# A change to a kernel

A Trainium2 kernel in Tile. Each change is traced through the code before it is run; then its result is given, and at the end why.

## The inputs

From the reference program:

~~~python
D_MODEL = 1024
BATCH = 1
SEQ = 2048
DEPTH = 1
CHUNK = 64
MIX_WIDTH = D_MODEL
POOL_WIDTH = MIX_WIDTH // 2
POOL_WINDOWS = (2, 4, 8, 16)
POOL_GROUPS = len(POOL_WINDOWS)
POOL_GROUP_DIM = POOL_WIDTH // POOL_GROUPS
DN_WIDTH = MIX_WIDTH - POOL_WIDTH
DN_HEADS = 4
DN_HEAD_DIM = DN_WIDTH // DN_HEADS
CONV_K = 4
IN_COLS = POOL_WIDTH + 4 * DN_WIDTH + 2 * DN_HEADS
MEM_LEN = 256
XA_HEADS = 4
XA_HEAD_DIM = D_MODEL // XA_HEADS
D_FF = 4 * D_MODEL
EPS = 1e-6
kernel_name = "hymba_pool_gdn_memxattn_layer"
_drawn_inputs = setup_inputs
def setup_inputs(seed: int = 0) -> dict:
    key = jax.random.key(seed)
    ks = jax.random.split(key, 24)
    def nrm(k, shape, scale):
        return jax.random.normal(k, shape, jnp.float32) * scale
    def gain(k, shape):
        return 1.0 + 0.05 * jax.random.normal(k, shape, jnp.float32)
    L = DEPTH
    return {
        "x": nrm(ks[0], (BATCH, SEQ, D_MODEL), 1.0),
        "mem": nrm(ks[1], (BATCH, MEM_LEN, D_MODEL), 1.0),
        "norm_mix_g": gain(ks[2], (L, D_MODEL)),
        "w_in": nrm(ks[3], (L, D_MODEL, IN_COLS), D_MODEL ** -0.5),
        "w_pool": nrm(ks[4], (L, POOL_GROUPS, POOL_GROUP_DIM, POOL_GROUP_DIM), POOL_GROUP_DIM ** -0.5),
        "pool_scale": gain(ks[5], (L, POOL_WIDTH)),
        "conv_w": nrm(ks[6], (L, CONV_K, 3 * DN_WIDTH), CONV_K ** -0.5),
        "a_log": jnp.log(jax.random.uniform(ks[7], (L, DN_HEADS), jnp.float32, 1.0, 16.0)),
        "dt_bias": 0.5 + 0.1 * jax.random.normal(ks[8], (L, DN_HEADS), jnp.float32),
        "dn_out_norm_g": gain(ks[9], (L, DN_HEAD_DIM)),
        "w_out": nrm(ks[10], (L, MIX_WIDTH, D_MODEL), MIX_WIDTH ** -0.5),
        "norm_xattn_g": gain(ks[11], (L, D_MODEL)),
        "mem_norm_g": gain(ks[12], (L, D_MODEL)),
        "w_xq": nrm(ks[13], (L, D_MODEL, D_MODEL), D_MODEL ** -0.5),
        "w_xk": nrm(ks[14], (L, D_MODEL, D_MODEL), D_MODEL ** -0.5),
        "w_xv": nrm(ks[15], (L, D_MODEL, D_MODEL), D_MODEL ** -0.5),
        "w_xo": nrm(ks[16], (L, D_MODEL, D_MODEL), D_MODEL ** -0.5),
        "norm_mlp_g": gain(ks[17], (L, D_MODEL)),
        "w_up": nrm(ks[18], (L, D_MODEL, D_FF), D_MODEL ** -0.5),
        "w_down": nrm(ks[19], (L, D_FF, D_MODEL), D_FF ** -0.5),
        "final_norm_g": gain(ks[20], (D_MODEL,)),
    }
def setup_inputs(seed=0):
    import zlib
    import numpy as np
    out = dict(_drawn_inputs(seed))
    spreads = {}
    factors = {'dt_bias': 8.0,
     'dn_out_norm_g': 3.243,
     'norm_xattn_g': 8.0,
     'mem_norm_g': 8.0,
     'norm_mlp_g': 6.526}
    for name, (base, spread) in spreads.items():
        noise = np.random.default_rng([zlib.crc32(name.encode()), seed]).standard_normal(out[name].shape)
        drawn = base * np.exp(spread * noise) if base else spread * noise
        out[name] = __import__('jax').numpy.asarray(drawn.astype(out[name].dtype))
    for name, factor in factors.items():
        out[name] = (out[name] * factor).astype(out[name].dtype)
    return out
~~~

## The kernel

This version passes the check below. Parts that the changes do not touch are left out, as marked.

~~~python
from contextlib import ExitStack
import concourse.bass as bass
import concourse.tile as tile
from concourse import bass_utils, mybir
from concourse.masks import make_identity
from concourse._compat import with_exitstack
F32 = mybir.dt.float32
F32R = mybir.dt.float32r
BF16 = mybir.dt.bfloat16
AF = mybir.ActivationFunctionType
ALU = mybir.AluOpType
P = 128
S = 2048
D = 1024
DFF = 4096
MEM = 256
H = 4
TB = 512
NB = S // TB
NT = TB // P
KC = D // P
EPS = 1e-6
WINDOWS = (2, 4, 8, 16)
C_U, C_Q, C_K, C_V, C_Z = 0, 512, 1024, 1536, 2048
SW = 1056
G1, K1, K2, Q1, V1, HN, VO, TS, ND, PD = 3, 3, 2, 4, 5, (17, 17, 17, 16), 4, 0, 3, 1
@with_exitstack
def hymba_layer(ctx: ExitStack, tc: tile.TileContext, x, mem, norm_mix_g, w_in, w_pool, pool_scale, conv_w,
# ... lines 29 to 35 left out
    wp = ctx.enter_context(tc.tile_pool(name="wp", bufs=3))
    sm = ctx.enter_context(tc.tile_pool(name="sm", bufs=2))
    dram = ctx.enter_context(tc.tile_pool(name="dram", bufs=1, space=bass.MemoryType.DRAM))
    ps_acc = ctx.enter_context(tc.tile_pool(name="ps_acc", bufs=4, space=bass.MemoryType.PSUM))
    ps_tr = ctx.enter_context(tc.tile_pool(name="ps_tr", bufs=2, space=bass.MemoryType.PSUM))
    ps_dl = ctx.enter_context(tc.tile_pool(name="ps_dl", bufs=2, space=bass.MemoryType.PSUM))
    yT_d = [dram.tile([D, TB], F32, tag=f"yT_d{i}", name=f"yT_d{i}") for i in range(NB)]
    wop_d = dram.tile([TB, D], F32, tag="wop_d", name="wop_d")
    wqk_d = dram.tile([D, D], F32, tag="wqk_d", name="wqk_d")
    vwo_d = dram.tile([D, D], F32, tag="vwo_d", name="vwo_d")
    kTm_d = dram.tile([D, MEM], F32, tag="kTm_d", name="kTm_d")
    vTm_d = dram.tile([D, MEM], F32, tag="vTm_d", name="vTm_d")
    NS = NB // 2
# ... lines 49 to 55 stand in the diff
    def acc_tile(nm):
        return ps_acc.tile([P, 512], F32, tag="acc", name=nm)
    def tr_tile(nm):
        return ps_tr.tile([P, 512], F32, tag="tr", name=nm)
    def dl_tile(nm):
        return ps_dl.tile([P, 512], F32, tag="dl", name=nm)
    ident = const.tile([P, P], F32, tag="ident", name="ident")
    make_identity(nc, ident)
    ones = const.tile([P, P], F32, tag="ones", name="ones")
    nc.vector.memset(ones, 1.0)
    mhalf = const.tile([P, 16], F32, tag="mhalf", name="mhalf")
    nc.vector.memset(mhalf, -0.5)
    def wsplit(src, a, n, nm):
        raw = wp.tile([P, SW], F32, tag="w32", name=f"ws_{nm}")[:, :a * n]
        nc.sync.dma_start(raw.rearrange("p (a n) -> p a n", a=a), src)
        hi = wp.tile([P, SW], F32R, tag="whi", name=f"wh_{nm}")[:, :a * n]
        lo = wp.tile([P, SW], F32R, tag="wlo", name=f"wl_{nm}")[:, :a * n]
        split_ps(hi, lo, raw)
        return hi.rearrange("p (a n) -> p a n", a=a), lo.rearrange("p (a n) -> p a n", a=a)
    def split_ps(hi, lo, ps, gain=None):
        if gain is None:
            nc.scalar.copy(hi, ps)
            nc.vector.tensor_tensor(lo, ps, hi.bitcast(F32), ALU.subtract)
        else:
            nc.scalar.activation(hi, ps, AF.Copy, scale=gain)
            nc.vector.scalar_tensor_tensor(lo, ps, gain, hi.bitcast(F32), ALU.mult, ALU.subtract)
    def mm3(ps, lh, ll, rh, rl, first, last):
        nc.tensor.matmul(ps, lhsT=lh, rhs=rh, start=first, stop=False)
        nc.tensor.matmul(ps, lhsT=lh, rhs=rl, start=False, stop=False)
        nc.tensor.matmul(ps, lhsT=ll, rhs=rh, start=False, stop=last)
    def powmh(dst, src, add):
        nc.scalar.activation(dst, src, AF.Copy, bias=add)
        nc.gpsimd.tensor_tensor(dst, dst, mhalf[:, :dst.shape[-1]], ALU.pow)
    def rms_scale(dst, src, nm):
        ss = sm.tile([P, 1], F32, tag="ss", name=f"ss_{nm}", bufs=4)
        nc.scalar.activation(dst, src, AF.Square, scale=1.0 / 32, accum_out=ss)
        rs = sm.tile([P, 1], F32, tag="rs", name=f"rs_{nm}", bufs=4)
        powmh(rs, ss, EPS)
        return rs
# ... lines 95 to 99 left out
    cvp = rctx.enter_context(tc.tile_pool(name="cvp", bufs=2, side="right"))
    def quad(w, kh, nh):
        return w[kh * TB:(kh + 1) * TB, nh * TB:(nh + 1) * TB]
    def y_mat(key):
        if key in ("s", "v"):
            return wqk_d if key == "s" else vwo_d
        i = int(key[1])
        return n3_d[i] if key[0] == "n" else w_down[i * D:(i + 1) * D, :]
    def y_half(key, kh):
        if key == "o":
            return wop_d if kh == 0 else w_out[TB:D, :]
# ... lines 111 to 117 stand in the diff
        def fetch(u):
            c, h = units[u]
            t_ = alloc(f"cb_{key}_{u}")
            v = t_.rearrange("p (b a n) -> p b a n", b=2, a=2)
# ... lines 122 to 132 stand in the diff
            v = t_.rearrange("p (j n) -> p j n", j=4)
            y11, y12, y21, y22 = v[:, 0], v[:, 1], v[:, 2], v[:, 3]
            eng.tensor_tensor(y11, y12, y11, ALU.subtract)
            eng.tensor_tensor(y12, y22, y12, ALU.subtract)
            eng.tensor_tensor(y22, y22, y11, ALU.subtract)
            eng.tensor_tensor(y21, y21, y22, ALU.subtract)
            nc.gpsimd.dma_start(place(sums_d[key]), v)
            yield
    with ExitStack() as actx:
        dp = actx.enter_context(tc.tile_pool(name="dp", bufs=1))
        d2 = actx.enter_context(tc.tile_pool(name="d2", bufs=2))
        sma = actx.enter_context(tc.tile_pool(name="sma", bufs=2))
        def transposed_operand(src_tiles, ntok, gain, nm):
            res = []
            per = 512 // ntok
            for d0 in range(0, KC, per):
                hi = hp.tile([P, 512], F32R, tag="hhi", name=f"hhi_{nm}_{d0}")
                lo = hp.tile([P, 512], F32R, tag="hlo", name=f"hlo_{nm}_{d0}")
                for dd in range(per):
                    d = d0 + dd
                    pt = tr_tile(f"ptr_{nm}_{d}")
                    for t, st in enumerate(src_tiles):
                        nc.tensor.transpose(pt[:, t * P:(t + 1) * P], st[:, d * P:(d + 1) * P], ident)
                    sl = slice(dd * ntok, (dd + 1) * ntok)
                    split_ps(hi[:, sl], lo[:, sl], pt[:, :ntok], gain[:, d:d + 1])
                    res.append((hi[:, sl], lo[:, sl]))
# ... lines 159 to 166 left out
        def dense(gen):
# ... lines 168 to 174 left out
        def x_load(b):
            bk = Blk()
            bk.xts = []
            for t in range(NT):
                xt = xp.tile([P, D], F32, tag="xt", name=f"xt_{b}_{t}")
                nc.sync.dma_start(xt, x[b * TB + t * P:b * TB + (t + 1) * P, :])
                jk = d2.tile([P, D], BF16, tag="jk", name=f"jk_{b}_{t}", bufs=1)
                rs = rms_scale(jk, xt, f"x{b}_{t}")
                nc.vector.tensor_scalar_mul(xt, xt, rs)
                bk.xts.append(xt)
# ... lines 185 to 195 left out
        nc.gpsimd.affine_select(out=inc4, in_=inc4, pattern=[[0, H], [1, P]], base=0, channel_multiplier=-1,
                                compare_op=ALU.is_ge, fill=0.0)
        gt = dp.tile([P, P], F32, tag="gt", name="gt")
        nc.gpsimd.memset(gt, 1.0)
        nc.gpsimd.affine_select(out=gt, in_=gt, pattern=[[-1, P]], base=-1, channel_multiplier=1,
                                compare_op=ALU.is_ge, fill=0.0)
# ... lines 202 to 238 left out
        def proj_tm(b, bk, c0, n, done):
# ... lines 240 to 243 left out
            for t in range(NT):
# ... lines 245 to 249 left out
                done(t, ps)
                yield
        def proj_cm(b, bk, c0, done):
            for cc in range(0, 512, 256):
                ws = [wsplit(w_in_v[:, 4 * i:4 * i + 4, c0 + cc:c0 + cc + 256], 4, 256, f"in{b}_{c0 + cc}_{i}")
                      for i in range(2)]
                for c in range(2):
# ... lines 257 to 263 left out
                    done(cc // P + c, ps)
                    yield
        def gates(b, bk):
            ba = bk.ba
            bb, aa = ba[:, :, 0:4], ba[:, :, 4:8]
            nc.vector.tensor_tensor(aa, aa, dtb.unsqueeze(1).broadcast_to([P, NT, H]), ALU.add)
            ab = sma.tile([P, NT, 8], F32, tag="ab", name=f"ab_{b}")
            nc.vector.scalar_tensor_tensor(ab, ba, -1.0, ba, ALU.mult, ALU.max)
# ... lines 272 to 277 left out
            nc.vector.reciprocal(den, den)
            beta = sma.tile([P, NT, H], F32, tag="beta", name=f"beta_{b}")
            nc.vector.tensor_tensor(beta, mnb, den, ALU.mult)
            nc.scalar.activation(ab, ab, AF.Ln, bias=1.0)
            gg = sma.tile([P, NT, H], F32, tag="gg", name=f"gg_{b}")
            nc.vector.scalar_tensor_tensor(gg, aa, 0.0, ab[:, :, 4:8], ALU.max, ALU.add)
            nc.vector.tensor_tensor(gg, gg, nega.unsqueeze(1).broadcast_to([P, NT, H]), ALU.mult)
            lnb = sma.tile([P, NT, H], F32, tag="lnb", name=f"lnb_{b}")
            nc.vector.scalar_tensor_tensor(lnb, bb, 0.0, ab[:, :, 0:4], ALU.min, ALU.subtract)
            bk.at = at = [dp.tile([P, H, P], F32, tag=f"at{t}", name=f"at{t}_{b}") for t in range(NT)]
            gs = [sma.tile([P, NT, H], F32R, tag=f"gs{i}", name=f"gs{i}_{b}", bufs=1) for i in range(2)]
            nc.scalar.copy(gs[0], gg)
            nc.vector.tensor_tensor(gs[1], gg, gs[0].bitcast(F32), ALU.subtract)
            def masked(t):
                res = []
                for i, tag in enumerate(("gm", "hx")):
                    m_ = d2.tile([P, H, P], F32R, tag=tag, name=f"gm{i}_{b}_{t}")
                    nc.gpsimd.tensor_tensor(m_, inc4, gs[i].bitcast(F32)[:, t, :].unsqueeze(2).broadcast_to([P, H, P]),
                                            ALU.mult)
                    res.append(m_)
# ... lines 298 to 311 left out
            nc.vector.tensor_tensor(bk.kds, tail, beta, ALU.mult)
            bk.gates = True
            for t in range(NT):
# ... lines 315 to 317 left out
                if t + 2 < NT:
                    ms_.append(masked(t + 2))
                for h in range(H):
                    nc.scalar.activation(at[t][:, h, :], pd[:, h * P:(h + 1) * P], AF.Exp, bias=lnb[:, t, h:h + 1])
                nc.gpsimd.tensor_tensor(at[t], at[t], inc4, ALU.mult)
                yield
            bk.decay = True
        def conv_silu(b, ps, ch, dst):
            raw = cvp.tile([P, 527], F32, tag="raw", name=f"raw_{b}_{ch}")
            nc.gpsimd.tensor_copy(raw[:, 0:3], halo[:, ch, :])
            nc.scalar.copy(raw[:, 3:515], ps)
            if b < NB - 1:
                nc.gpsimd.tensor_copy(halo[:, ch, :], raw[:, 512:515])
            ac = cvp.tile([P, 527], F32, tag="cac", name=f"cac_{b}_{ch}")
            a5 = ac[:, :512]
            nc.vector.tensor_scalar_mul(a5, raw[:, 0:512], g_cv[:, 0, ch:ch + 1])
            for j in range(1, 4):
                nc.vector.scalar_tensor_tensor(a5, raw[:, j:j + 512], g_cv[:, j, ch:ch + 1], a5, ALU.mult, ALU.add)
# ... lines 336 to 341 left out
        def sumsq(pt, nm):
            ss = sma.tile([P, NT], F32, tag="sq4", name=f"sq4_{nm}", bufs=6)
            for t in range(NT):
                jk = d2.tile([P, P], BF16, tag="jq", name=f"jq_{nm}_{t}")
                nc.scalar.activation(jk, pt[:, t * P:(t + 1) * P], AF.Square, accum_out=ss[:, t:t + 1])
            return ss
        def k_head(b, bk, h, ps):
# ... lines 349 to 352 left out
            ss = sumsq(pt, f"k{b}_{h}")
            rk = sma.tile([P, NT], F32, tag="rk", name=f"rk_{b}_{h}", bufs=4)
            powmh(rk, ss, EPS)
            kd = bk.kd
            nc.vector.tensor_tensor(kd[:, h], pt.rearrange("p (t c) -> p t c", t=NT),
                                    rk.unsqueeze(2).broadcast_to([P, NT, P]), ALU.mult)
# ... lines 359 to 362 left out
            nc.scalar.copy(bk.kT[:, h, :], pk)
            bk.nk += 1
            while not hasattr(bk, "gates"):
                yield
            nc.gpsimd.tensor_tensor(kd[:, h], kd[:, h], bk.kds[:, :, h:h + 1].broadcast_to([P, NT, P]), ALU.mult)
        def q_head(b, bk, h, ps):
# ... lines 369 to 371 left out
            ss = sumsq(pt, f"q{b}_{h}")
            nc.gpsimd.tensor_scalar(bk.sq[:, :, h], ss, float(P), float(P) * EPS, ALU.mult, ALU.add)
            bk.nq += 1
        def v_head(b, bk, h, ps):
# ... lines 376 to 379 left out
            nc.scalar.copy(bk.vv[:, h], pt.rearrange("p (t c) -> p t c", t=NT))
            bk.nv += 1
        def inverse(b, bk):
            while bk.nk < H or not hasattr(bk, "decay"):
                yield
            yield
            UT = bk.UT = dp.tile([P, 16, P], F32, tag="UT", name=f"UT_{b}")
            for t in range(NT):
# ... lines 388 to 391 left out
                nc.vector.tensor_tensor(UT[:, 4 * t:4 * t + 4, :], pu.rearrange("p (h c) -> p h c", h=H), bk.at[t],
                                        ALU.mult)
            ub = dp.tile([64, 32, 32], F32, tag="ub", name=f"ub_{b}")
            dU = dram.tile([4, 16, 32, 32], F32, tag="dU", name=f"dU_{b}", bufs=2)
            for q4 in range(4):
                sl = slice(32 * q4, 32 * q4 + 32)
                nc.scalar.dma_start(dU[q4].rearrange("m r c -> r m c"), UT[sl, :, sl])
# ... lines 399 to 403 left out
            with tc.high_priority():
                for i in range(31, 0, -1):
                    w = 32 - i
                    tv = tb[:, :i * w].rearrange("p (r c) -> p r c", r=i)
                    nc.vector.tensor_tensor(tv, ub[:, 0:i, i:i + 1].broadcast_to([64, i, w]),
                                            xb[:, i:i + 1, i:32].broadcast_to([64, i, w]), ALU.mult)
                    nc.vector.tensor_tensor(xb[:, 0:i, i:32], xb[:, 0:i, i:32], tv, ALU.subtract)
            dX = dram.tile([4, 16, 32, 32], F32, tag="dX", name=f"dX_{b}", bufs=2)
            nc.scalar.dma_start(dX.rearrange("q m r c -> (q m) r c"), xb)
            for q4 in range(4):
                sl = slice(32 * q4, 32 * q4 + 32)
                nc.scalar.dma_start(Dm[sl, :, sl], dX[q4].rearrange("m r c -> r m c"))
            yield from hold(HN[b])
            threads.append(horner(b, bk, (0, 2)))
            threads.append(horner(b, bk, (1, 3)))
        def horner(b, bk, ts):
            UT = bk.UT
            for t in ts:
# ... lines 422 to 435 left out
                cur = Dm[:, m4, :]
                for it in range(3):
# ... lines 438 to 447 left out
                    cur = nx
# ... lines 449 to 462 left out
        def chain(b, bk):
            while not (hasattr(bk, "qk") and bk.nv == H):
                yield
            vv, kT, qT, kd, at, UT = bk.vv, bk.kT, bk.qT, bk.kd, bk.at, bk.UT
            for t in range(NT):
# ... lines 468 to 471 left out
                if not fst:
# ... lines 473 to 484 left out
                    nc.vector.tensor_tensor(oq, p2.rearrange("p (h c) -> p h c", h=H),
                                            bk.gam[:, t, :].unsqueeze(2).broadcast_to([P, H, P]), ALU.mult)
# ... lines 487 to 492 left out
                nc.scalar.copy(wv, p3.rearrange("p (h c) -> p h c", h=H))
                yield
                if not (b == NB - 1 and t == NT - 1):
# ... lines 496 to 501 left out
                    else:
                        for h in range(H):
                            nc.vector.scalar_tensor_tensor(Sst[:, h, :], Sst[:, h, :], bk.tot[:, t, h:h + 1],
                                                           p5[:, h * P:(h + 1) * P], ALU.mult, ALU.add)
                p4 = (dl_tile if b == NB - 1 else acc_tile)(f"p4_{b}_{t}")
                for h in range(H):
                    nc.tensor.matmul(p4[:, h * P:(h + 1) * P], lhsT=at[t][:, h, :], rhs=wv[:, h, :],
# ... lines 509 to 512 left out
                else:
                    nc.vector.tensor_tensor(ov, p4.rearrange("p (h c) -> p h c", h=H), oq, ALU.add)
                threads.append(y_tile(b, bk, t))
                yield
        def y_tile(b, bk, t):
# ... lines 518 to 524 left out
            nc.gpsimd.tensor_tensor(s2, sq[:, t, :], sq[:, t, :], ALU.mult)
            nc.gpsimd.tensor_tensor(s2, s2, ms, ALU.mult)
            nc.gpsimd.tensor_scalar(s2, s2, 1.0 / P, EPS, ALU.mult, ALU.add)
            nc.gpsimd.tensor_tensor(s2, s2, mhalf[:, :H], ALU.pow)
            nc.gpsimd.tensor_tensor(s2, s2, sq[:, t, :], ALU.mult)
            while bk.nz < NT:
                yield
            nc.gpsimd.tensor_tensor(zt[t], zt[t], s2.unsqueeze(2).broadcast_to([P, H, P]), ALU.mult)
            nc.vector.tensor_tensor(zt[t], zt[t], ov, ALU.mult)
# ... lines 534 to 540 left out
            nc.scalar.dma_start(yT_d[b][TB:D, t * P:(t + 1) * P].rearrange("(h p) s -> p h s", p=P), yst)
        def pool_group(b, g, ps):
            w = WINDOWS[g]
            raw = cvp.tile([P, 527], F32, tag="raw", name=f"rawu_{b}_{g}")
            nc.gpsimd.tensor_copy(raw[:, 0:15], uhalo[:, g, :])
            nc.scalar.copy(raw[:, 15:527], ps)
            if b < NB - 1:
                nc.gpsimd.tensor_copy(uhalo[:, g, :], raw[:, 512:527])
            cur, sh, off = raw, 1, 0
            while sh < w:
                nxt = cvp.tile([P, 527], F32, tag="cac" if sh in (1, 4) else "sT", name=f"pl_{b}_{g}_{sh}")
                off += sh
                nc.gpsimd.tensor_tensor(nxt[:, off:527], cur[:, off:527], cur[:, off - sh:527 - sh], ALU.add)
                cur, sh = nxt, sh * 2
            po = cvp.tile([P, 527], F32, tag="cac", name=f"po_{b}_{g}")
            nc.vector.scalar_tensor_tensor(po[:, 0:512], cur[:, 15:527], 1.0 / w, raw[:, 15:527],
                                           ALU.mult, ALU.subtract)
            if b == 0:
                nc.vector.tensor_tensor(po[:, 0:w], cur[:, 15:15 + w], invc[:, 0:w], ALU.mult)
                nc.vector.tensor_tensor(po[:, 0:w], po[:, 0:w], raw[:, 15:15 + w], ALU.subtract)
# ... lines 561 to 565 left out
        def w_pool_out():
# ... lines 567 to 574 left out
            nxt = transposed(0)
            yield
            for g in range(4):
                wpT = nxt
                if g < 3:
                    nxt = transposed(g + 1)
                for hf in range(2):
                    wo = ht(f"wo_{g}_{hf}")
                    nc.sync.dma_start(wo, w_out[g * P:(g + 1) * P, hf * 512:(hf + 1) * 512])
                    wn = ht(f"wn_{g}_{hf}")
                    pw = acc_tile(f"pw_{g}_{hf}")
                    nc.tensor.matmul(pw, lhsT=wpT, rhs=wo, start=True, stop=True)
                    nc.scalar.copy(wn, pw)
                    nc.scalar.dma_start(wop_d[g * P:(g + 1) * P, hf * 512:(hf + 1) * 512], wn)
                yield
        def mem_proj(wsrc, dst, nm):
            mts = []
            for t in range(2):
                ss = sma.tile([P, 2], F32, tag="ss2", name=f"ss2_{nm}_{t}")
                halves = []
                for i in range(2):
# ... lines 596 to 598 left out
                    nc.scalar.activation(jk, mt, AF.Square, scale=1.0 / 32, accum_out=ss[:, i:i + 1])
                    halves.append(mt)
                rs = sma.tile([P, 1], F32, tag="rs", name=f"rsm_{nm}_{t}", bufs=4)
                nc.gpsimd.tensor_tensor(rs, ss[:, 0:1], ss[:, 1:2], ALU.add)
                powmh(rs, rs, EPS)
                for mt in halves:
                    nc.vector.tensor_scalar_mul(mt, mt, rs)
                mts.append(halves)
            yield
            mT = []
            for d0 in range(0, KC, 2):
                hi = hp.tile([P, 512], F32R, tag="hhi", name=f"mhi_{nm}_{d0}")
                lo = hp.tile([P, 512], F32R, tag="hlo", name=f"mlo_{nm}_{d0}")
                for dd in range(2):
# ... lines 613 to 617 left out
                    sl = slice(dd * MEM, (dd + 1) * MEM)
                    split_ps(hi[:, sl], lo[:, sl], pt[:, :MEM], g_mem[:, d:d + 1])
                    mT.append((hi[:, sl], lo[:, sl]))
# ... lines 621 to 623 left out
            for cc in range(0, D, 256):
                ws = [wsplit(wv_[:, 4 * i:4 * i + 4, cc:cc + 256], 4, 256, f"{nm}_{cc}_{i}") for i in range(2)]
                og = ht(f"{nm}og_{cc}")
                for c in range(2):
# ... lines 628 to 632 left out
                    nc.scalar.copy(og[:, c * MEM:(c + 1) * MEM], ps[:, :MEM])
                    yield
                nc.scalar.dma_start(dv_[:, cc // P:cc // P + 2, :], og.rearrange("p (k m) -> p k m", k=2))
        def mem_load(src, nm):
            sv = src.rearrange("(k p) m -> p k m", p=P)
            res = []
            for i in range(4):
                raw = ht(f"{nm}st_{i}")
                nc.sync.dma_start(raw.rearrange("p (k m) -> p k m", k=2), sv[:, 2 * i:2 * i + 2, :])
                hi = hp.tile([P, 512], F32R, tag="hhi", name=f"{nm}hi_{i}")
                lo = hp.tile([P, 512], F32R, tag="hlo", name=f"{nm}lo_{i}")
                split_ps(hi, lo, raw)
                res += [(hi[:, c * MEM:(c + 1) * MEM], lo[:, c * MEM:(c + 1) * MEM]) for c in range(2)]
            return res
        def mem_qk():
# ... lines 648 to 650 left out
            def prep(h):
                qs = []
                for i in range(4):
                    q_ = ht(f"wq_{h}_{i}").rearrange("p (k e) -> p k e", k=2)
                    nc.sync.dma_start(q_, wq_v[:, 2 * i:2 * i + 2, h * 256:(h + 1) * 256])
                    qs.append(q_)
                wqT = []
                for e in range(2):
                    hi = wp.tile([P, SW], F32R, tag="whi", name=f"wqh_{h}_{e}")
                    lo = wp.tile([P, SW], F32R, tag="wlo", name=f"wql_{h}_{e}")
                    for i in range(2):
# ... lines 662 to 665 left out
                        split_ps(hi[:, i * 512:(i + 1) * 512], lo[:, i * 512:(i + 1) * 512], pt)
                    wqT.append((hi, lo))
                return wqT
            for h in range(H):
                wqT = prep(h)
                yield
                for k in range(KC):
# ... lines 673 to 679 left out
                    nc.scalar.copy(og[:, k % 2, :], ps[:, :MEM])
# ... lines 681 to 684 left out
        def mem_vo():
            vTm = mem_load(vTm_d, "lv")
            for h in range(H):
                ws = [wsplit(w_xo[(2 * h + e) * P:(2 * h + e + 1) * P, :].unsqueeze(1), 1, D, f"xo_{h}_{e}")
                      for e in range(2)]
                for mc in range(2):
                    for hf in range(2):
# ... lines 692 to 698 left out
                        nc.scalar.copy(og, ps)
# ... lines 700 to 707 left out
        def sums_out():
            for c in range(4):
                ys = [ht(f"so_{c}_{i}") for i in range(4)]
                for i, y_ in enumerate(ys):
                    nc.sync.dma_start(y_, y_quad("o", i // 2, i % 2)[c * P:(c + 1) * P, :])
                y11, y12, y21, y22 = ys
                nc.gpsimd.tensor_tensor(y11, y12, y11, ALU.subtract)
                nc.gpsimd.tensor_tensor(y12, y22, y12, ALU.subtract)
                nc.gpsimd.tensor_tensor(y22, y22, y11, ALU.subtract)
                nc.gpsimd.tensor_tensor(y21, y21, y22, ALU.subtract)
                for i, y_ in enumerate(ys):
                    nc.gpsimd.dma_start(sums_d["o"][i, c // 2, :, c % 2 * TB:(c % 2 + 1) * TB], y_)
                yield
        for b in range(NB):
            bk = nxt_blk
            bk.nk = bk.nq = bk.nv = bk.nz = 0
            bk.T = set()
# ... lines 725 to 735 left out
            dense(proj_tm(b, bk, C_Z + 256, 264, z2_done))
            threads.append(gates(b, bk))
            bk.kT = dp.tile([P, H, TB], F32, tag="kT", name=f"kT_{b}")
            bk.kd = dp.tile([P, H, NT, P], F32, tag="kd", name=f"kd_{b}")
            dense(proj_cm(b, bk, C_K, lambda h, ps: threads.append(k_head(b, bk, h, ps))))
            threads.append(inverse(b, bk))
            bk.qT = dp.tile([P, H, TB], F32, tag="qT", name=f"qT_{b}")
            bk.sq = sma.tile([P, NT, H], F32, tag="sq", name=f"sq_{b}")
            dense(proj_cm(b, bk, C_Q, lambda h, ps: threads.append(q_head(b, bk, h, ps))))
            threads.append(qk(b, bk))
            bk.vv = dp.tile([P, H, NT, P], F32, tag="vv", name=f"vv_{b}")
            dense(proj_cm(b, bk, C_V, lambda h, ps: threads.append(v_head(b, bk, h, ps))))
            threads.append(chain(b, bk))
            dense(proj_cm(b, bk, C_U, lambda g, ps: pool_group(b, g, ps)))
            dense(proj_tm(b, bk, C_Z, 256, z1_done))
            if b + 1 < NB:
                nxt_blk = x_load(b + 1)
            if b == 0:
                dense(mem_proj(w_xk, kTm_d, "xk"))
                dense(w_pool_out())
            elif b == 1:
                dense(beside(mem_proj(w_xv, vTm_d, "xv"), sums_out()))
            elif b == 2:
                dense(mem_qk())
            else:
                while any(th.gi_code.co_name.endswith("_head") for th in threads):
                    step()
                rctx.close()
                winT = rctx.enter_context(tc.tile_pool(name="winT", bufs=2, side="right", reuse_waits="tile"))
        first = {}
        def prep_first():
            for nm in ("sh", "sl", "th", "tl"):
                first[nm] = [winT.tile([P, D], F32R, tag=nm, name=f"{nm}_f{i}") for i in range(2)]
            for c in range(4):
                for src, hi, lo in ((yT_d[0], "sh", "sl"), (wop_d, "th", "tl")):
                    raw = ht(f"rf_{hi}_{c}")
# ... lines 772 to 779 stand in the diff
            step()
        for _ in range(4):
            next(pf)
            step()
        while threads:
            step()
    hpl = ctx.enter_context(tc.tile_pool(name="hpl", bufs=8, reuse_waits="tile"))
    ap_ = ctx.enter_context(tc.tile_pool(name="ap", bufs=10, reuse_waits="tile"))
    wx = ctx.enter_context(tc.tile_pool(name="wx", bufs=2, reuse_waits="tile"))
    tr = ctx.enter_context(tc.tile_pool(name="tr", bufs=3, reuse_waits="tile"))
# ... lines 790 to 792 left out
    macros = [(kind, sb, 0) for kind in "osv" for sb in range(NS)]
    macros += [(kind, sb, g) for sb in range(NS) for g in range(DFF // D) for kind in "ud"]
# ... lines 795 to 797 left out
    def wtile(pool, tag, nm, dt=F32, **kw):
        return pool.tile([P, D], dt, tag=tag, name=nm, **kw)
    nraw = [0]
    def loads(n):
        mc, j = steps[n]
        kind, sb, g = mc
        m, nm = mac[mc], f"{n}"
        if kind != "d" and j in (1, 2):
            for q in {1: ("11", "21"), 2: ("12", "22")}[j]:
                k0, c0 = (TB if q[1] == "2" else 0), int(q[0]) - 1
                if kind == "u":
                    src = wup_v[:, k0 // P:k0 // P + 4, g * D + c0 * TB:g * D + (c0 + 1) * TB]
                else:
                    src = {"o": yT_d, "s": n1_d, "v": pT_d}[kind]
                    src = src[2 * sb + c0] if kind == "o" else src[sb][:, c0 * TB:(c0 + 1) * TB]
                    src = src[k0:k0 + TB, :].rearrange("(k p) n -> p k n", p=P)
                m[q] = []
                for i in range(2):
                    t_ = wp.tile([P, SW], F32, tag=("w32", "whi", "wlo")[nraw[0] % 3], name=f"x{q}_{nm}_{i}")[:, :D]
                    nraw[0] += 1
                    nc.sync.dma_start(t_.rearrange("p (k f) -> p k f", k=2), src[:, 2 * i:2 * i + 2, :])
                    m[q].append(t_)
        if n == 0:
            return
        key = {"u": f"n{sb}", "d": f"w{g}"}.get(kind, kind)
        T = m.setdefault("T", {})[j] = []
        for i in range(2):
            if n == 1 and i == 0:
                t_ = wp.tile([P, SW], F32, tag="wlo", name=f"t_{nm}_{i}")[:, :D]
            else:
                t_ = wtile(tr, "tr", f"t_{nm}_{i}")
            if j in (1, 2, 3):
                kh, nh = {1: (0, 0), 2: (1, 0), 3: (1, 1)}[j]
                src = y_quad(key, kh, nh)[i * 2 * P:(i + 1) * 2 * P, :]
                nc.sync.dma_start(t_.rearrange("p (k n) -> p k n", k=2), src.rearrange("(k p) n -> p k n", p=P))
            else:
                nc.sync.dma_start(t_, sums_d[key][{5: 0, 7: 1, 4: 2, 6: 3}[j], i])
            T.append(t_)
    def prep(n):
        mc, j = steps[n]
        kind, sb, g = mc
        m, nm = mac[mc], f"{n}"
        if kind == "d" and j == 1:
            up = mac["u", sb, g]
            m["11"], m["12"], m["21"], m["22"] = up["c11"], up["c21"], up["c12"], up["c22"]
# ... lines 843 to 862 stand in the diff
        mc = macros[k]
        kind = mc[0]
        m = mac[mc]
        eng = nc.vector if kind == "d" or k <= NA else nc.gpsimd
        if part == 0:
            for i in range(2):
                eng.tensor_tensor(m["21"][i], m["11"][i], m["21"][i], ALU.subtract)
        elif part == 1:
            m["N"] = [wtile(ap_, "a", f"n_{k}_{i}") if kind == "d" else wtile(wx, "wn", f"n_{k}_{i}") for i in range(2)]
            for i in range(2):
                eng.tensor_tensor(m["N"][i], m["22"][i], m["21"][i], ALU.subtract)
        elif part == 2:
            for i in range(2):
                eng.tensor_tensor(m["11"][i], m["N"][i], m["11"][i], ALU.add)
        else:
            for i in range(2):
                eng.tensor_tensor(m["12"][i], m["12"][i], m["N"][i], ALU.subtract)
    NA = 2 * 3
    cur = {}
    def rows(kind, sb):
        pool, tag = (hpl, "h") if sb == 0 or kind == "d" else (ap_, "a")
        res = [wtile(pool, tag, f"{kind}r{sb}_{t}") for t in range(8)]
        if kind != "s":
            src = x[sb * D:(sb + 1) * D, :] if kind == "o" else h_d[sb]
            for t in range(8):
                nc.sync.dma_start(res[t], src[t * P:(t + 1) * P, :])
        return res
# ... lines 890 to 896 stand in the diff
        kind, sb, g = mc
        m, nm = mac[mc], f"{n}"
        if kind == "d" and g == DFF // D - 1 and j == 1:
            m["gf"] = [prp.tile([P, TB], F32, tag="pw", name=f"gf{sb}_{i}") for i in range(2)]
            for i in range(2):
                nc.sync.dma_start(m["gf"][i], final_norm_g[i * TB:(i + 1) * TB].partition_broadcast(P))
        S, T = m["S"].pop(j), m["TT"].pop(j)
        alpha = j in (1, 6, 7, 4)
        key = "A" if alpha else "B"
        start, last = j in (1, 2, 5), j in (4, 2, 3)
        if start:
            if alpha:
                m[key] = [acc_tile(f"A{nm}_{t}") for t in range(4)]
            else:
                m[key] = [(tr_tile if t < 2 else dl_tile)(f"B{nm}_{t}") for t in range(4)]
        for t in range(4):
            ps = m[key][t]
            for c in range(4):
                sh, sl = S[c // 2]
                th, tl = T[c // 2]
                a0, b0 = c % 2 * TB + t * P, c % 2 * TB
                for i_, (l_, r_) in enumerate(((sh, th), (sh, tl), (sl, th))):
# ... lines 919 to 921 left out
            yield lambda t=t, ps=ps: {"u": evac_up, "s": evac_sc}.get(kind, evac_add)(n, j, t, ps)
    def evac_up(n, j, t, ps):
        m, nm = mac[steps[n][0]], f"{n}"
        q = {1: "c11", 2: "c11", 6: "c12", 7: "c22", 5: "c22", 4: "c21", 3: "c12"}[j]
        if t == 0 and q not in m:
            m[q] = [wtile(ap_, "a", f"{q}_{nm}_{i}") for i in range(2)]
        whole = m[q][t // 2]
        o_ = whole[:, t % 2 * TB:t % 2 * TB + TB]
        if j in (1, 6, 7):
            nc.scalar.copy(o_, ps)
# ... lines 932 to 934 left out
        else:
            nc.vector.tensor_tensor(o_, ps, o_, ALU.add)
        if t % 2 == 1:
            def rest():
                if j != 4:
                    nc.scalar.activation(whole, whole, AF.Relu)
                nc.scalar.activation(whole, whole, AF.Square)
            return rest
    PLACE = {1: (0, 0), 2: (0, 0), 6: (0, 1), 7: (4, 1), 5: (4, 1), 4: (4, 0), 3: (0, 1)}
    def evac_add(n, j, t, ps):
        (kind, sb, g), _ = steps[n]
# ... lines 946 to 952 stand in the diff
            for i, gf in enumerate(mac[kind, sb, g]["gf"]):
                hv = h_[:, i * TB:(i + 1) * TB]
                nc.vector.scalar_tensor_tensor(hv, hv, rs, gf, ALU.mult, ALU.mult)
            nc.sync.dma_start(out[sb * D + (r + t) * P:sb * D + (r + t + 1) * P, :], h_)
    def evac_sc(n, j, t, ps):
        (kind, sb, g), _ = steps[n]
        r, c0 = PLACE[j]
        pr = cur[kind, sb][r + t][:, c0 * TB:(c0 + 1) * TB]
        if j in (1, 6, 7):
            nc.scalar.copy(pr, ps)
            return
        src = ps
        if j != 4:
            nc.vector.tensor_tensor(pr, ps, pr, ALU.add)
            src = pr
        sv, pv = [v.rearrange("p (h m) -> p h m", h=2) for v in (src, pr)]
        mx = sm.tile([P, 2], F32, tag="mx", name=f"mx{n}_{t}", bufs=4)
        nc.vector.tensor_reduce(mx, sv, mybir.AxisListType.X, ALU.max)
        rs, nrs = rowsc[sb, r // 4]
        nc.vector.tensor_scalar_mul(mx, mx, nrs[:, t:t + 1])
        def rest():
            sx = sm.tile([P, 2], F32, tag="sx", name=f"sx{n}_{t}", bufs=4)
            for i in range(2):
                nc.scalar.activation(pv[:, i, :], sv[:, i, :], AF.Exp, bias=mx[:, i:i + 1], scale=rs[:, t:t + 1],
                                     accum_out=sx[:, i:i + 1])
            def scaled():
                nc.vector.reciprocal(sx, sx)
                nc.scalar.activation(pv[:, 0, :], pv[:, 0, :], AF.Copy, scale=sx[:, 0:1])
                if sb == 0:
                    nc.scalar.activation(pv[:, 1, :], pv[:, 1, :], AF.Copy, scale=sx[:, 1:2])
                else:
                    nc.vector.tensor_scalar_mul(pv[:, 1, :], pv[:, 1, :], sx[:, 1:2])
            return scaled
        return rest
    rowsc = {}
    def squares(kind, sb, half):
        hs = cur[kind, sb][4 * half:4 * half + 4]
        ss = sm.tile([P, 4], F32, tag="ss4", name=f"ss{kind}{sb}_{half}", bufs=2)
# ... lines 991 to 1001 stand in the diff
                                      for i in range(2)]
# ... lines 1003 to 1010 stand in the diff
        for half in (1, 0):
            dst = {"o": n1_d, "s": pT_d, "v": n3_d}[kind][sb][:, half * TB:(half + 1) * TB]
            src = cur[kind, sb][4 * half:4 * half + 4]
            for d0 in range(0, KC, 2):
                pts = []
                for d in (d0, d0 + 1):
                    pt = (tr_tile if d % 2 else dl_tile)(f"pt{kind}{sb}_{half}_{d}")
                    for t in range(4):
                        nc.tensor.transpose(pt[:, t * P:(t + 1) * P], src[t][:, d * P:(d + 1) * P], ident)
                    pts.append((d, pt))
                def out_(pts=pts):
                    for d, pt in pts:
                        nr = prp.tile([P, TB], F32, tag="pw", name=f"nr{kind}{sb}_{half}_{d}")
                        if d % 2 == 0:
                            if gain is None:
                                nc.scalar.copy(nr, pt)
                            else:
                                nc.scalar.activation(nr, pt, AF.Copy, scale=gain[:, d:d + 1])
                        elif gain is None:
                            nc.vector.tensor_copy(nr, pt)
                        else:
                            nc.vector.tensor_scalar_mul(nr, pt, gain[:, d:d + 1])
# ... lines 1033 to 1064 stand in the diff
        normed = side and macros[k - 1][0] != "s"
        if side and idx == 0:
            tu[k] = turned(*macros[k - 1][:2])
# ... lines 1068 to 1080 stand in the diff
                if normed and idx == 0:
# ... lines 1082 to 1117 stand in the diff
            loads(n + 2)
        if n + 1 < len(steps):
            for _ in prep(n + 1):
                pass
        if idx == 0:
            if k > NA + 1:
                open_rows(k)
            adds(k, 0)
            adds(k, 1)
        elif idx == 1:
            adds(k, 2)
            adds(k, 3)
        sum_units(k, idx)
        for ev in chains(n):
            after(after(after([ev])))
# ... lines 1133 to 1135 left out
    m0["S"] = {1: list(zip(first["sh"], first["sl"]))}
    m0["TT"] = {1: list(zip(first["th"], first["tl"]))}
    loads(2)
    open_rows(0)
    for ev in chains(0):
        after(after(after([ev])))
# ... lines 1142 to 1144 left out
    for _ in prep(1):
        pass
    adds(0, 0)
    adds(0, 1)
    E_ = mybir.EngineType
    with tc.manual_schedule(engines={E_.PE}):
        with tc.manual_schedule(engines={E_.Activation, E_.DVE, E_.Pool}):
            for n in range(1, 7 * (NA + 1)):
                step_fixed(n)
            close_fixed()
        for n in range(7 * (NA + 1), len(steps)):
# ... lines 1156 to 1159 left out
_OUTS = [((1, S, D), 'float32')]
def kernel(**inputs):
# ... lines 1162 to 1168 left out
    for name in _INS:
        a = _np.ascontiguousarray(inputs[name])
        arrays[f"in_{name}_dram"] = a
        args.append(nc.dram_tensor(f"in_{name}_dram", a.shape, _mybir.dt.from_np(a.dtype), kind="ExternalInput").ap())
    for i, (shape, dtype) in enumerate(_OUTS):
        dt = _mybir.dt.from_np(_np.dtype(dtype))
        args.append(nc.dram_tensor(f"out_{i}_dram", shape, dt, kind="ExternalOutput").ap())
# ... lines 1176 to 1180 left out
~~~

## The check

Each version is built for the chip and then run in the instruction-level simulator with its race detector on. The run must end, and the outputs must be finite and agree with the reference within bounds. A version can fail by a data race, a semaphore race, a deadlock, NaN or inf, wrong values, a read of memory that it has not written, or a refusal by the build. The simulator fills memory that was never written with NaN and refuses most reads of bytes that still belong to an earlier tile. Tile gives a tile its slot at its first write; tiles of one tag take their slots in the order in which the code first writes them, while other ready work may be reordered; a deadlock over slots is found when the kernel is built. The race detector takes semaphore waits and drains, with what follows from them, as order. Queue order serves between TensorE's matmuls and transposes, except in the row-tile case below; on another engine it does not order a compute instruction's write after an earlier compute instruction's read, whatever the distance. It also counts as data races, when nothing orders them, two engines on one PSUM bank and 32-partition quadrant, reads included; two matmuls from different row tiles of one tiling mode into one bank and quadrant; and two Pool instructions in which different Q7 cores both read or both write the same 16 partitions, the cores being counted from each operand's start partition. A wait on an engine's compute instruction covers its earlier compute instructions. Most reads of SBUF or PSUM bytes last written under another tensor's name are refused, padding included.

## Change 1, to the kernel above

~~~diff
--- before.py
+++ after.py
@@ -49,7 +49,7 @@
     h_d = [dram.tile([D, D], F32, tag=f"h_d{i}", name=f"h_d{i}") for i in range(NS)]
     n1_d, pT_d, n3_d = [[dram.tile([D, D], F32, tag=f"{nm}{i}", name=f"{nm}{i}") for i in range(NS)]
                         for nm in ("n1_d", "pT_d", "n3_d")]
-    lo_d = {key: dram.tile([7, 2, P, D], F32, tag=f"lo_{key}", name=f"lo_{key}") for key in "osv"}
+    lo_d = {key: dram.tile([7, 2, P, D], F32, tag=f"lo_{key}", name=f"lo_{key}") for key in "sv"}
     LO = {1: 0, 2: 1, 3: 2, 5: 3, 7: 4, 4: 5, 6: 6}
     sums_d = {key: dram.tile([4, 2, P, D], F32, tag=f"sums_{key}", name=f"sums_{key}")
               for key in ["o", "s", "v"] + [f"n{i}" for i in range(NS)] + [f"w{i}" for i in range(DFF // D)]}
@@ -111,7 +111,7 @@
         return y_mat(key)[kh * TB:(kh + 1) * TB, :]
     def y_quad(key, kh, nh):
         return y_half(key, kh)[:, nh * TB:(nh + 1) * TB]
-    def sums(key, alloc, eng):
+    def sums(key, alloc, eng, depth, stop):
         W = TB // 2
         src = [y_half(key, kh).rearrange("(c p) (a n) -> c p a n", p=P, a=2) for kh in range(2)]
         units = [(c, h) for c in range(4) for h in range(2)]
@@ -122,11 +122,15 @@
             for b in range(2):
                 nc.gpsimd.dma_start(v[:, b], src[b][c, :, :, h * W:(h + 1) * W])
             return t_
-        nxt = fetch(0)
+        ready = []
+        def fill(u, n, end):
+            while len(ready) < n and u + len(ready) < end:
+                ready.append(fetch(u + len(ready)))
         for u, (c, h) in enumerate(units):
-            t_ = nxt
-            if u + 1 < len(units):
-                nxt = fetch(u + 1)
+            end = len(units) if u >= stop else stop
+            fill(u, depth, end)
+            t_ = ready.pop(0)
+            fill(u + 1, depth, end)
             c0 = c % 2 * TB + h * W
             def place(dst):
                 return dst[:, c // 2, :, c0:c0 + W].rearrange("j p n -> p j n")
@@ -772,8 +776,6 @@
                     nc.sync.dma_start(raw, src[c * P:(c + 1) * P, 0:TB])
                     sl = slice(c % 2 * TB, (c % 2 + 1) * TB)
                     split_ps(first[hi][c // 2][:, sl], first[lo][c // 2][:, sl], raw)
-                if c % 2 == 1:
-                    nc.sync.dma_start(lo_d["o"][0, c // 2], first["tl"][c // 2].bitcast(F32))
                 yield
         pf = prep_first()
         for _ in mem_vo():
@@ -843,20 +845,20 @@
         raw = m[{1: "11", 2: "12", 6: "N", 7: "21", 5: "11", 4: "22", 3: "12"}[j]]
         S, T = m.setdefault("S", {}).setdefault(j, []), m.setdefault("TT", {}).setdefault(j, [])
         w_ = win[(n + 1) % 2]
-        known = kind in "osv" and sb > 0
+        known = kind in "sv" and sb > 0
         for i in range(2):
             T.append([wtile(w_, a, f"{a}_{nm}_{i}", F32R) for a in ("th", "tl")])
             if known:
                 nc.gpsimd.dma_start(T[i][1].bitcast(F32), lo_d[kind][LO[j], i])
         for i in range(2):
             S.append([wtile(w_, a, f"{a}_{nm}_{i}", F32R) for a in ("sh", "sl")])
-            split_ps(*S[i], raw[i])
+            nc.scalar.copy(S[i][0], raw[i])
+            nc.scalar.copy(T[i][0], m["T"][j][i])
             yield
-            if known:
-                nc.scalar.copy(T[i][0], m["T"][j][i])
-            else:
-                split_ps(*T[i], m["T"][j][i])
-                if kind in "osv":
+            nc.vector.tensor_tensor(S[i][1], raw[i], S[i][0].bitcast(F32), ALU.subtract)
+            if not known:
+                nc.vector.tensor_tensor(T[i][1], m["T"][j][i], T[i][0].bitcast(F32), ALU.subtract)
+                if kind in "sv":
                     nc.sync.dma_start(lo_d[kind][LO[j], i], T[i][1].bitcast(F32))
             yield
     def adds(k, part):
@@ -890,7 +892,9 @@
     def open_rows(k):
         if k < len(macros):
             kind, sb, g = macros[k]
-            if kind in "osv" or (kind == "d" and g == 0):
+            if kind == "d" and g == 0 and sb == 0:
+                cur[kind, sb] = cur["v", sb]
+            elif kind in "osv" or (kind == "d" and g == 0):
                 cur[kind, sb] = rows(kind, sb)
     def chains(n):
         mc, j = steps[n]
@@ -946,7 +950,11 @@
         r, c0 = PLACE[j]
         h_ = cur[kind, sb][r + t]
         sl = slice(c0 * TB, c0 * TB + TB)
-        nc.vector.tensor_tensor(h_[:, sl], ps, h_[:, sl], ALU.add)
+        if kind == "d":
+            nc.vector.scalar_tensor_tensor(h_[:, sl], ps, rowsc["v", sb, r // 4][:, t:t + 1], h_[:, sl],
+                                           ALU.mult, ALU.add)
+        else:
+            nc.vector.tensor_tensor(h_[:, sl], ps, h_[:, sl], ALU.add)
         if kind == "d" and g == DFF // D - 1 and j in (4, 3):
             jk = jp.tile([P, D], BF16, tag="jk", name=f"fj{sb}_{r + t}")
             rs = rms_scale(jk, h_, f"f{sb}_{r + t}")
@@ -991,11 +999,16 @@
         for t, h_ in enumerate(hs):
             jk = jp.tile([P, D], BF16, tag="jk", name=f"nj{kind}{sb}_{half}_{t}")
             nc.scalar.activation(jk, h_, AF.Square, scale=1.0 / 32, accum_out=ss[:, t:t + 1])
-            nc.sync.dma_start(h_d[sb][(4 * half + t) * P:(4 * half + t + 1) * P, :], h_)
+            if kind == "o" or sb > 0:
+                nc.sync.dma_start(h_d[sb][(4 * half + t) * P:(4 * half + t + 1) * P, :], h_)
             if t == 1:
                 yield
-        rs = sm.tile([P, 4], F32, tag="rs4", name=f"rs{kind}{sb}_{half}", bufs=2)
-        powmh(rs, ss, EPS)
+        if kind == "o":
+            rs = sm.tile([P, 4], F32, tag="rs4", name=f"rs{kind}{sb}_{half}", bufs=2)
+            powmh(rs, ss, EPS)
+        else:
+            rowsc["v", sb, half] = rs = sm.tile([P, 4], F32, tag="rv", name=f"rv{sb}_{half}", bufs=4)
+            nc.vector.tensor_scalar_add(rs, ss, EPS)
         yield
         if kind == "o":
             rowsc[sb, half] = pair = [sm.tile([P, 4], F32, tag=f"rw{i}", name=f"rw{i}_{sb}_{half}", bufs=4)
@@ -1003,8 +1016,7 @@
             nc.vector.tensor_scalar_mul(pair[0], rs, 0.0625)
             nc.vector.tensor_scalar_mul(pair[1], rs, -0.0625)
         else:
-            for t, h_ in enumerate(hs):
-                nc.vector.tensor_scalar_mul(h_, h_, rs[:, t:t + 1])
+            nc.vector.reciprocal(rs, rs)
         yield
     def turned(kind, sb):
         gain = {"o": g_xat, "s": None, "v": g_mlp}[kind]
@@ -1033,32 +1045,40 @@
                         nc.sync.dma_start(dst[d * P:(d + 1) * P, :], nr)
                 yield out_
     plan = {}
+    dense = (4, 4, 4, 5, 5, 5, 6, 6)
+    late = (3, 3, 4, 4, 5, 5, 6, 6)
     full = (2, 2, 3, 3, 4, 4, 5, 5)
-    late = (3, 3, 4, 4, 5, 5, 6, 6)
-    for k, i, where in (("s", 0, full), ("v", 1, full), ("n0", 5, (4, 4, 4, 5, 5, 5, 6, 6)), ("w0", 6, late),
-                        ("w1", 7, full), ("n1", 8, late), ("w2", 9, full), ("w3", 11, full)):
-        alloc = {0: lambda nm: wtile(ap_, "a", nm), 5: lambda nm: wtile(hpl, "h", nm)}
-        alloc = alloc.get(max(i - 1, 0) if i < 2 else i, lambda nm: wtile(wx, "wn", nm))
-        for idx in where:
-            plan.setdefault((i, idx), []).append((k, alloc))
-    gens = {}
-    def sum_units(i, idx, half=None):
+    for k, where in (("s", [(0, i) for i in (1, 2, 2, 3, 3, 4, 4, 5)]),
+                     ("v", [(b, i) for b in (1, 3) for i in (3, 4, 5, 6)]),
+                     ("w0", [(2, i) for i in (1, 3, 4, 5)] + [(6, i) for i in (3, 4, 5, 6)]),
+                     ("n0", [(5, i) for i in dense]), ("w1", [(7, i) for i in full]),
+                     ("n1", [(8, i) for i in late]), ("w2", [(9, i) for i in full]), ("w3", [(11, i) for i in full])):
+        for at in where:
+            plan.setdefault(at, []).append(k)
+    gens, now = {}, [0]
+    def side_tile(nm):
+        if now[0] < NA and not (nm[:5] == "cb_n0" and nm[-1] in "135"):
+            return wtile(ap_, "a", nm)
+        return wtile(wx, "wn", nm)
+    def sum_units(i, idx, t=None):
         todo = plan.get((i, idx), ())
-        if half is not None:
-            todo = todo[:1] if half == 0 else todo[1:]
-        for k, alloc in todo:
+        now[0] = i
+        if t is not None:
+            todo = todo[max(t - 4 + len(todo), 0):max(t - 3 + len(todo), 0)]
+        for k in todo:
             if k not in gens:
-                gens[k] = sums(k, alloc, nc.vector if i <= NA else nc.gpsimd)
+                gens[k] = sums(k, side_tile, nc.vector if i <= NA else nc.gpsimd, {"s": 3, "n0": 2}.get(k, 1),
+                               4 if k in ("v", "w0") else 0)
             next(gens[k])
     held, sq, tu = [], {}, {}
-    then, outs = [], []
+    second, then, outs = [], [], []
     def after(fs):
         return [r_ for r_ in [f_() for f_ in fs] if r_ is not None]
     def step_fixed(n):
         k, idx = divmod(n, 7)
         mc = macros[k]
         loads(n + 2)
-        if idx == 5 and (k < NA or k == NA):
+        if idx == 5:
             open_rows(k + 1)
         pr = prep(n + 1)
         side = 0 < k <= NA
@@ -1068,13 +1088,15 @@
         for t, ev in enumerate(chains(n)):
             if t < 2:
                 next(pr, None)
+            done, exps, scal = outs[:], second[:], then[:]
+            outs[:] = []
+            after(done)
+            second[:] = after(held)
+            held[:] = []
+            then[:] = after(exps)
+            if t < 2:
                 next(pr, None)
-            done = outs[:]
-            outs[:] = []
-            if t < 2:
-                after(done)
-            second = after(held)
-            held[:] = []
+            after(scal)
             if t == 1:
                 for _ in pr:
                     pass
@@ -1082,36 +1104,32 @@
                     next(sq[k - 1, 1])
                 if normed and idx == 1:
                     next(sq[k - 1, 0])
-                if 0 < idx < 3:
-                    adds(k, idx + 1)
-            third = after(second)
-            if t > 1:
-                after(done)
-            after(then)
-            then[:] = third
+            if t == 2 and 0 < idx < 3:
+                adds(k, idx + 1)
             if side and (idx, t) in ((0, 2), (0, 3), (2, 0), (2, 1), (2, 2), (2, 3), (3, 0), (3, 1)):
                 outs.append(next(tu[k]))
             held.append(ev)
             if k < NA and mc[0] != "s" and idx == 6:
-                if t == 1:
+                if t == 2:
                     sq[k, 1] = squares(mc[0], mc[1], 1)
-                if t in (1, 2):
+                if t in (2, 3):
                     next(sq[k, 1])
             if normed and idx == 0:
                 if t == 1:
                     sq[k - 1, 0] = squares(*macros[k - 1][:2], 0)
                 if t in (1, 2):
                     next(sq[k - 1, 0])
-            if idx == 6 and k < NA and t % 2 == 1:
-                adds(k + 1, t // 2)
-            if t % 2 == 1:
-                sum_units(k, idx, t // 2)
+            if idx == 6 and k < NA and t > 1:
+                adds(k + 1, t - 2)
+            sum_units(k, idx, t)
     def close_fixed():
-        second = after(held)
-        third = after(second)
+        for _ in range(4):
+            then_, exps = then[:], second[:]
+            second[:] = after(held)
+            held[:] = []
+            then[:] = after(exps)
+            after(then_)
         after(outs)
-        after(then)
-        after(third)
     def step_free(n):
         k, idx = divmod(n, 7)
         if n + 2 < len(steps):
~~~

### Trace

1. Hunks in order.
- `lo_d` loses key "o".
- `sums` takes `depth` and `stop`; prefetch goes through a `ready` list.
- The store of `first["tl"]` into `lo_d["o"]` goes.
- `prep`: hi copies on ScalarE first, lo subtractions on VectorE after the yield.
- `open_rows`: `cur["d",0]` aliases `cur["v",0]`.
- `evac_add`: for "d", multiply by `rowsc["v",...]` and add.
- `squares`: the v0 store to `h_d` goes; new tag "rv" (4 bufs of [P,4]); rows stay unscaled.
- `plan`/`side_tile`/`sum_units`: new schedule and pools for the side tiles.
- `step_fixed`/`close_fixed`: `second` persists, so each stage runs one slot later.

2. Is `lo_d["o"]` still used? `known = kind in "sv" and sb > 0` and `if kind in "sv":` remove both accesses. For o1 the raw T is loaded anyway, because `loads` builds `m["T"]` for every j, and T lo comes from `m["T"][j][i]` minus T hi. For s and v, sb=0 stores all seven LO indices and sb=1 reads them. Closed.

3. Does `prep` still write each operand before use? S hi and T hi are written, then S lo reads S hi, and T lo reads T hi unless `known`, when the DMA fills it. There are four yields as before; `step_fixed` takes two at t=0, two at t=1, then exhausts it. Every operand is written before `chains(n+1)`. Raw values: "11" for j=1 is read in the step before the macro, ahead of `adds(k,2)` at idx 1, t=2. "12" for j=2 is read in idx 0, ahead of `adds(k,3)` at idx 2. Closed.

4. Is the algebra right? MLP input was r·h with r=(ss+EPS)^-0.5; it is now h. Since relu(r·u)² = r²·relu(u)², and the down product is linear by row, each "d" contribution needs r² = 1/(ss+EPS). `tensor_scalar_add(rs, ss, EPS)` then `reciprocal(rs, rs)` gives that. `PLACE` gives r 0 or 4, row tile r+t; the scale is half `r // 4`, column t, which is the column `squares` filled. Residual h must be unscaled: the scaling loop is gone. The final norm follows the last add. Values grow by the row rms in fp32, with the hi/lo split kept; `Square` is far from fp32 limits at these input scales. Mixing of rows of differing rms by the seven-product scheme costs relative rounding only. Closed.

5. Operands: one PSUM tensor `ps`, an SBUF [P,1] pointer scalar and SBUF `h_`. The Trainium skill's PSUM page allows a VectorE instruction one PSUM tensor input, and pointer scalars do not count. Output is fp32 SBUF. Legal. Tag "rv" has 4 bufs and 2 sb × 2 halves are created, so none is recycled. Growth is 64 data bytes per partition; no total can be formed.

6. Are all three segments of `squares` driven? Half 1 of macro k: created at idx 6, t=2, next at t=2 and t=3; third next at idx 0, t=1 of k+1. Rows 4..7 finish with j=4, assuming the step order is 1,2,6,7,5,4,3 (that line is left out, but PLACE and `j in (4, 3)` agree). Their last evac runs at idx 6, t=0, before t=2. Half 0's last evac runs at idx 0, t=0; `squares` starts at t=1. For v1 (k=5), `reciprocal` for half 1 comes at k=6 idx 0 and for half 0 at idx 1, both far before the d macros of sb=1. Closed.

7. Does anything read the unwritten `h_d[0]` of v? `rows("d",0)` is no longer called. `rows("v",0)` reads what "o" stored, and v1 stores `h_d[1]` for d1. The v0 rows lie in `hpl` (`sb == 0`), 8 tiles of 8 bufs. Does another first write need an `hpl` slot while they live? n0 used it; `side_tile` now returns only `ap_` or `wx`. d1 rows open at k=15, after d0's last macro k=13. Closed.

8. Does the alias destroy v0 before its transposes? Those run at k=5; d0 writes at k=7. Closed.

9. `ap_` (10 slots). At k=0, s with depth 3: unit 0 fetches 0,1,2, pops 0, fetches 3; 4 live. Units 1..6 follow in idx 2..4; fetch 7 is reached at idx 3. `open_rows(1)` at idx 5 wants 8 slots; at most tile 7 is still unfinished: 9 of 10. At k=1 and k=3, v with depth 1 keeps 2 live beside 8 rows: 10. With stop 4, unit 3's second fill has `end` 4 and fetches nothing, so no tile is held across k=2; unit 4 fetches 4 and 5. w0 units 0..3 at k=2 likewise keep 2.

10. n0 at k=5, depth 2. Unit 0 fetches 0 (`ap_`), 1 (`wx`), 2 (`ap_`). Unit 2 holds 2 and 4 in `ap_`, 3 in `wx`. Unit 5 fetches 7 with 6 live and 4 done. `ap_` never needs more than 2 beside v1's 8 rows. `wx` holds 1 and 3, then 3 and 5. N for k=6 is written at idx 6, t=3, when 5 is finished (idx 5, t=3). k=5's own N ends at idx 2, t=2. w0 units 4..7 use `wx` at k=6 from idx 3, after N's last read. Fits.

11. u0's tiles at k=6: c11 takes the two spares left by n0 units 6 and 7. c12's first write (ScalarE, idx 2, t=1) waits for rows 4..7, whose last transposes are issued in that same slot. Do those transposes wait on ScalarE work behind c12? Their PSUM slots come from B tiles evacuated by idx 2, t=0, and `after(done)` precedes `after(held)`. No cycle is visible.

12. Are sums complete before use? s ends at k=0 (used k=2); v at k=3 idx 6 (first load at n=28); n0 at n=41 (load 44 at n=42), with `n3_d[0]` complete at k=5 idx 3; w0 at n=48 (load 51 at n=49). Slices: length 1 runs at t=3; length 3 at t=1,2,3. Each key gets 8 calls for 8 yields.

13. Delayed stages. An s row of j=3, t=3: evac idx 0 t=0, exp t=1, scale t=2; half 0 is transposed from (2,2). j=4's exp reads `ps` in `acc` as late as idx 6, t=1; the next A tiles come at idx 0. `close_fixed` makes four passes, enough for held, rest and scaled; c12's relu and square precede `adds(7,0)`. "mx" and "sx" have 4 bufs for a one-slot life. Closed.

14. `dense` is rebound as a tuple only after every generator run that calls it; the other callers of `sums` would sit in left-out lines, and none is visible.

15. No fault found. The riskiest new access is the in-place use of v0's rows as d0's residual, closed by `cur[kind, sb] = cur["v", sb]` together with the removed scaling. Slot counts in `ap_` and `wx` are tight but close; a slot cycle under the fixed orders is the remaining risk. The forecast is a pass.

Verdict before the run: it passes the check (chance of passing: 82 in 100).

### Result

The version passed the check. It also gave the right result on a Trainium2 chip.

## Why change 1 passed

A near version deadlocked:

~~~text
DeadlockException: Deadlock detected!
Tile x21_56_0_14815 (needed by I-14816, InstDMACopy from kernel.py::820) is waiting for a slot of tag 'whi' of pool 'wp' (bufs=3); all of that tag's slots are held by x11_42_1_13447, x12_43_0_13546, x22_43_1_13552.
Tile x11_56_1_14813 (needed by I-14814, InstDMACopy from kernel.py::820) is waiting for a slot of tag 'w32' of pool 'wp' (bufs=3); all of that tag's slots are held by x11_42_0_13445, x21_42_1_13451, x22_43_0_13550.
Tile x21_56_1_14817 (needed by I-14818, InstDMACopy from kernel.py::820) is waiting for a slot of tag 'wlo' of pool 'wp' (bufs=3); all of that tag's slots are held by x11_56_0_14811, x12_43_1_13548, x21_42_0_13449.
[cut]
~~~

From that version to this one:

~~~diff
--- before.py
+++ after.py
@@ -1068,5 +1068,5 @@
         for k in todo:
             if k not in gens:
-                gens[k] = sums(k, side_tile, nc.vector if i <= NA else nc.gpsimd, 3 if k in ("s", "n0") else 1,
+                gens[k] = sums(k, side_tile, nc.vector if i <= NA else nc.gpsimd, {"s": 3, "n0": 2}.get(k, 1),
                                4 if k in ("v", "w0") else 0)
             next(gens[k])
~~~

The differing line changes only the `n0` side work at k=5, where v1's eight rows leave two of the ten `ap_` slots. `side_tile` puts units 1, 3 and 5 in `wx`, the rest in `ap_`.

At depth 2 each fetch finds a slot that is free or whose last unit is finished: unit 2 fetches 4 with 0 done, unit 5 fetches 7 with 4 done. The entry `"n0": 2` keeps this true.

At depth 3, unit 4 runs `fill(u + 1, depth, end)` before its own work and fetches 7. The two spare slots hold 4, still unstored, and 6. Tile 7's loads and unit 4's `nc.gpsimd.dma_start(place(sums_d[key]), v)` are both Pool instructions, and `tc.manual_schedule` covers Pool. The load therefore waits for a slot that only a later Pool store can help free.

The message shows the likely consequence, not this pair, and is cut. The eight raw tiles of k=6, named with 42 and 43, are never released, and with `x11_56_0_14811` they fill the nine `wp` slots, so the other loads for 56 wait. The deciding rule is from the code and the check: slot counts and first-write allocation under the fixed Pool order.

The trace in hindsight. Step 10 decided it: its tile-by-tile count of `n0` at depth 2, with "Unit 5 fetches 7 with 6 live and 4 done", is the condition that depth 3 breaks.

Step 10 does not mention that a fetch precedes its own unit's store in fixed Pool order, the reason a third `ap_` tile would block for ever. The pass settles the doubts of steps 11 and 15 about slot cycles, and the chip result supports the scaling algebra of step 4. Step 6 assumed the step order from a left-out line; step 14 rested on unseen callers of `sums`.

To carry over. When prefetch depth changes in a pool shared with long-lived rows under a fixed engine order, count live tiles at every fetch, including the current unit's tile if its releasing store comes later on the same engine.
